# A change to a kernel

A Trainium2 kernel in raw Bass. Each change is traced through the code before it is run; then its result is given, and at the end why.

## The inputs

From the reference program:

~~~python
D_MODEL = 1024
BATCH = 1
SEQ = 256
DEPTH = 1
DEC_BATCH = 8
DEC_SEQ = 8
PAST_LEN = 2048
PAGE_SIZE = 128
HEAD_DIM = 64
N_ATTN_HEADS = 12
D_ATTN = N_ATTN_HEADS * HEAD_DIM
D_CONV = D_MODEL - D_ATTN
CONV_WIDTH = 3
BRANCHES = ((128, 1), (512, 4), (2048, 16))
W_MAX = 2048
Q_BLOCK = 128
NUM_BUCKETS = 32
MAX_DISTANCE = 2048
N_EXPERTS = 32
TOP_K = 4
D_FF = D_MODEL
SWIGLU_LIMIT = 7.0
SWIGLU_ALPHA = 1.702
EXPERT_BLOCK = 128
DEEPNORM_ALPHA = (2 * DEPTH) ** 0.25
DEEPNORM_BETA = (8 * DEPTH) ** -0.25
LN_EPS = 1e-5
RMS_EPS = 1e-6
NEG_INF = -1e30
D_IN = 3 * D_ATTN + 3 * D_CONV
SPLITS = [D_ATTN, 2 * D_ATTN, 3 * D_ATTN, 3 * D_ATTN + D_CONV, 3 * D_ATTN + 2 * D_CONV]
kernel_name = 'hymba_dilated_conv_moe_step'
_drawn_inputs = setup_inputs
def setup_inputs(seed: int = 0) -> dict:
    key = jax.random.key(seed)
    ks = jax.random.split(key, 32)
    f32 = jnp.float32
    def nrm(k, shape, s):
        return s * jax.random.normal(k, shape, f32)
    n_keep = min(W_MAX, PAST_LEN)
    dm = D_MODEL
    return {
        'x_prompt': nrm(ks[0], (BATCH, SEQ, dm), 1.0),
        'x_sample': nrm(ks[1], (DEC_BATCH, DEC_SEQ, dm), 1.0),
        'cache_k': nrm(ks[2], (DEPTH, DEC_BATCH, n_keep, N_ATTN_HEADS, HEAD_DIM), 1.0),
        'cache_v': nrm(ks[3], (DEPTH, DEC_BATCH, n_keep, N_ATTN_HEADS, HEAD_DIM), 1.0),
        'state_conv': nrm(ks[4], (DEPTH, DEC_BATCH, CONV_WIDTH - 1, D_CONV), 1.0),
        'c_prompt': nrm(ks[5], (BATCH, dm), 1.0),
        'c_sample': nrm(ks[6], (DEC_BATCH, dm), 1.0),
        'w_ada': nrm(ks[7], (DEPTH, dm, 6 * dm), 0.2 * dm ** -0.5),
        'b_ada': nrm(ks[8], (DEPTH, 6 * dm), 0.01),
        'w_in': nrm(ks[9], (DEPTH, dm, D_IN), dm ** -0.5),
        'conv_w': nrm(ks[10], (DEPTH, CONV_WIDTH, D_CONV), CONV_WIDTH ** -0.5),
        'norm_attn_g': 1.0 + nrm(ks[11], (DEPTH, D_ATTN), 0.1),
        'norm_conv_g': 1.0 + nrm(ks[12], (DEPTH, D_CONV), 0.1),
        'w_o': nrm(ks[13], (DEPTH, dm, dm), DEEPNORM_BETA * dm ** -0.5),
        'ln1_g': 1.0 + nrm(ks[14], (DEPTH, dm), 0.1),
        'ln1_b': nrm(ks[15], (DEPTH, dm), 0.01),
        'rel_bias': nrm(ks[16], (NUM_BUCKETS, N_ATTN_HEADS), 0.5),
        'router_w': nrm(ks[17], (DEPTH, dm, N_EXPERTS), dm ** -0.5),
        'router_b': nrm(ks[18], (DEPTH, N_EXPERTS), 0.01),
        'w_up': nrm(ks[19], (DEPTH, N_EXPERTS, dm, 2 * D_FF), dm ** -0.5),
        'b_up': nrm(ks[20], (DEPTH, N_EXPERTS, 2 * D_FF), 0.01),
        'w_down': nrm(ks[21], (DEPTH, N_EXPERTS, D_FF, dm), DEEPNORM_BETA * D_FF ** -0.5),
        'b_down': nrm(ks[22], (DEPTH, N_EXPERTS, dm), 0.01),
        'ln2_g': 1.0 + nrm(ks[23], (DEPTH, dm), 0.1),
        'ln2_b': nrm(ks[24], (DEPTH, dm), 0.01),
    }
def setup_inputs(seed=0):
    import zlib
    import numpy as np
    out = dict(_drawn_inputs(seed))
    spreads = {}
    factors = {'router_b': 2.753, 'b_up': 8.0, 'b_down': 8.0, 'ln2_b': 5.71}
    for name, (base, spread) in spreads.items():
        noise = np.random.default_rng([zlib.crc32(name.encode()), seed]).standard_normal(out[name].shape)
        drawn = base * np.exp(spread * noise) if base else spread * noise
        out[name] = __import__('jax').numpy.asarray(drawn.astype(out[name].dtype))
    for name, factor in factors.items():
        out[name] = (out[name] * factor).astype(out[name].dtype)
    return out
~~~

## The kernel

This version passes the check below. Parts that the changes do not touch are left out, as marked.

~~~python
import concourse.bass as bass
from concourse import mybir
from contextlib import ExitStack
D = 1024
KC = D // 128
NE = 32
FF = 1024
HEADS, HD = 12, 64
DA, DC = HEADS * HD, 256
AC, CC = DA // 128, DC // 128
SEQ, NB, NS = 256, 8, 8
NTOK = SEQ + NB * NS
PAST = 2048
REC, OLD = 512, 768
KB = (REC + OLD) // 128
NCACHE = REC + OLD
WIN = 2 * NB * NS - NS
SB = NCACHE + WIN
TILES = [(0, 128), (128, 128), (256, 64)]
ALPHA = 2.0 ** 0.25
LN_EPS, RMS_EPS = 1e-5, 1e-6
MAIN, EXTRA = 64, 32
# ... lines 23 to 29 stand in the diff
AX = mybir.AxisListType
CONSTS = {}
def lay_consts():
    at = 0
# ... lines 34 to 38 left out
class Chain:
    def __init__(self, eng, sem):
        self.eng, self.sem, self.n, self.before, self.off = eng, sem, 0, 0, 0
    def __call__(self, ins):
        ins.then_inc(self.sem, 1)
        self.n += 1
        self.eng.wait_ge(self.sem, self.n + self.off)
# ... lines 46 to 51 left out
        self.before = turns * self.per + self.before
        self.off = self.before
def layer_kernel(nc, t, out, scratch, vectors):
    ctx = ExitStack()
    with ctx:
        def sem(name):
# ... lines 58 to 60 left out
        ps = ctx.enter_context(nc.psum_tensor("ps", [128, 4096], F32))
        def view(at, *dims):
            n = 1
            for d in dims:
                n *= d
            assert at + n <= TOTAL, (at, n)
            v = arena[:, at:at + n]
            if len(dims) == 2:
                v = v.rearrange("p (a b) -> p a b", a=dims[0])
            elif len(dims) == 3:
                v = v.rearrange("p (a b c) -> p a b c", a=dims[0], b=dims[1])
            return v
        def bank(b, a=0, z=512):
            return ps[:, 512 * b + a:512 * b + z]
        W = 0
        up_w = view(W, KC, 2 * FF)
        dn_w = view(W + KC * 2 * FF, KC, D)
        SLOTS, SLOT = 6, 4096
# ... lines 79 to 81 left out
        k_sb = view(KX, KB, DA)
        VX = KX + KB * DA
# ... lines 84 to 90 stand in the diff
        ada_sb = view(P, 3, 512)
        P += 1536
        rows_t = view(P, 2, 32); P += 64
        g_attn = view(P, 8); P += 8
# ... lines 95 to 101 left out
        gate_t = view(P, 3, ITEMS + 1); P += 3 * (ITEMS + 1)
        mask_t = view(P, 3, NE); P += 96
        lg = view(P, NE); P += NE
        ex = view(P, NE); P += NE
        flag_f = z_nat[:, 0:ITEMS + 2]
        flag_i = view(P, ITEMS + 2).bitcast(I32); P += ITEMS + 2
        cnt = view(P, NE); P += NE
        st = view(P, 96); P += 96
# ... lines 110 to 115 stand in the diff
        R5 = R4 + 6144
        R6 = R5 + 1316 + 640
        assert R6 + 1920 <= TOTAL, R6 + 1920
        ident = consts[:, 0:128]
        tri = consts[:, 128:256]
        iota = consts[:, 256:384]
# ... lines 122 to 132 left out
        mod_p = view(W + 18 * D, 3, D)
        mod_s = view(W + 21 * D, 3, D)
        p_bias = view(R2, HEADS, 256)
        pt_sb = view(R2, KB + 1, 96)
        qbd = view(R2 + (KB + 1) * 96, AC, 32)
        o_mask = view(R2 + (KB + 1) * 96 + AC * 32, 256)
        u2 = view(R2, 3, D)
        u_t = view(R3, KC, NTOK)
# ... lines 141 to 148 left out
        acc = view(R3, 3, D)
# ... lines 150 to 159 left out
        q_t = view(R4, AC, NTOK)
        k_t = view(R4 + 1920, AC, NTOK)
        v_nat = view(R4 + 3840, 3, DA)
# ... lines 163 to 167 left out
        ln1 = [view(R5, D), view(W + 16 * D, D)]
# ... lines 169 to 172 left out
        sel = view(R4 + 3072, 3, CAP)
# ... lines 174 to 185 left out
        bd_sb = view(R5 + 2 * D, D)
        gt_sb = view(R5 + 3 * D, NTOK)
        rank_t = view(R5 + 3 * D + NTOK, 3, ITEMS + 1)
# ... lines 189 to 195 left out
        vec_out, mod_in, mod_late, x_late = sem("vec_out"), sem("mod_in"), sem("mod_late"), sem("x_late")
# ... lines 197 to 202 left out
        bup_in, bup_used, up_used, dn_used = map(sem, ("bup_in", "bup_used", "up_used", "dn_used"))
        const_in, c_in, rows_in, bada_in, bada_late, x_ready, tabc_in = map(
            sem, ("const_in", "c_in", "rows_in", "bada_in", "bada_late", "x_ready", "tabc_in"))
        zeroed, sig_done, c_ready, ct_done, ct_ready, rows_done, rows_ready = map(
            sem, ("zeroed", "sig_done", "c_ready", "ct_done", "ct_ready", "rows_done", "rows_ready"))
        xt_done, xt_copied, ada_ready, adat_done, u_ready = map(
            sem, ("xt_done", "xt_copied", "ada_ready", "adat_done", "u_ready"))
        tab_done, tab_ready, scr_out, hb_in, pb_done, pb_ready = map(
            sem, ("tab_done", "tab_ready", "scr_out", "hb_in", "pb_done", "pb_ready"))
        proj_done, proj_act, proj_dve = map(sem, ("proj_done", "proj_act", "proj_dve"))
        kn_done, kn_dve, kn_act, zl_ready, zn_done, zn_ready = map(
            sem, ("kn_done", "kn_dve", "kn_act", "zl_ready", "zn_done", "zn_ready"))
        out_kv, out_y = sem("out_kv"), sem("out_y")
        sb_done, sb_ready, bsel_ready = sem("sb_done"), sem("sb_ready"), sem("bsel_ready")
        ps_done, pmax_ready, pexp_ready, pnorm_ready, pt_done, pt_copied, pv_done, po_copied = map(
            sem, ("ps_done", "pmax_ready", "pexp_ready", "pnorm_ready", "pt_done", "pt_copied", "pv_done", "po_copied"))
        qbd_ready, kt_done, kt_dve, kt_act, s_done, s_max, s_exp, st_done, st_act, st_dve = map(
            sem, ("qbd_ready", "kt_done", "kt_dve", "kt_act", "s_done", "s_max", "s_exp", "st_done", "st_act", "st_dve"))
        v_used, sv_done, om_ready, so_done, so_copied = map(
            sem, ("v_used", "sv_done", "om_ready", "so_done", "so_copied"))
        tail_in, sq_ready, og_ready, ss_done, var_ready, sd_ready, wo_done = map(
# ... lines 224 to 231 stand in the diff
        ga_done, xn_ready, gathered_turned_done, xe_ready, selt_done, selt_ready, sc_done, sc_added = map(
            sem, ("ga_done", "xn_ready", "gathered_turned_done", "xe_ready", "selt_done", "selt_ready", "sc_done", "sc_added"))
        g2_done, y_done = sem("g2_done"), sem("y_done")
        ch_v, ch_end = sem("vector_chain"), sem("vector_chain_at_the_end")
        UNITS = [("q", c, 128 * c, "act") for c in range(AC)]
# ... lines 237 to 240 left out
        for c in range(CC):
            UNITS += [("C", c, 3 * DA + DC + 128 * c, "act"), ("h", c, 3 * DA + 2 * DC + 128 * c, "dve")]
# ... lines 243 to 248 stand in the diff
        LAG = 4
        KN_AT = {12: 0, 13: 1, 14: 2}
# ... lines 251 to 253 left out
        def unit_bank(u):
            return u % PB if u < LATE else 6 + u % 2
# ... lines 256 to 258 left out
        KEYS_FROM = 12
        def first_keys(s):
            at = 4 * (s - KEYS_FROM)
# ... lines 262 to 272 left out
        def _(sp):
            sp.dma_start(consts, t["consts"]).then_inc(const_in, 16)
            for n, what in enumerate(RING):
# ... lines 276 to 278 left out
                if n == 2:
                    for j in range(4):
                        src = t["b_ada"].rearrange("o (m j c) -> j o m c", m=3, j=4)[j]
# ... lines 282 to 285 left out
                if what[0] == "ada":
                    _, m, kp = what
                    src, dst = wada_d[:, 2 * kp:2 * kp + 2, 2048 * m:2048 * m + 2048], ring_ada[n % SLOTS]
                else:
                    src, dst = win_d[:, :, 512 * what[1]:512 * what[1] + 512], ring_in_w[n % SLOTS]
# ... lines 291 to 315 left out
            def load_keys(cache, b, before):
                for half in range(2):
                    sp.wait_ge(kt_done, before * 18 + AC * half + AC)
                    load_low(cache, k_sb, b, half, k_low_in[half])
                sp.wait_ge(kt_done, before * 18 + 3 * AC)
# ... lines 321 to 329 left out
            for b in range(1, NB - 1):
                load_values(slice(b, b + 1), b)
                if b < NB - 2:
                    load_keys(ck, slice(b + 2, b + 3), b + 1)
            def load_expert(e, slot_free):
                if slot_free is not None:
                    sp.wait_ge(bup_used, slot_free)
# ... lines 337 to 356 stand in the diff
            sp.wait_ge(so_copied, NB)
# ... lines 358 to 370 stand in the diff
                load_expert(e, i)
# ... lines 372 to 385 left out
        def _(pool):
            pool.wait_ge(tab_ready, 1)
            pool.dma_start(scratch, tab_sb[0:HEADS, :]).then_inc(scr_out, 16)
            pool.wait_ge(scr_out, 16)
            pool.wait_ge(ring_in[4], 16)
            pool.dma_start(hb, bass.AP(scratch.tensor, 0, [[1, 128], [384, HEADS], [1, 256]])).then_inc(hb_in, 16)
# ... lines 392 to 397 left out
            pool.dma_start(out[3][0, 0].rearrange("(a p) h e -> p a (h e)", p=128), v_nat[:, 0:2, :]).then_inc(out_kv, 16)
            pool.dma_start(out[6][0].rearrange("b s h e -> (b s) (h e)"), v_nat[0:64, 2, :]).then_inc(out_kv, 16)
# ... lines 400 to 403 left out
            for j in range(4):
# ... lines 405 to 417 stand in the diff
        @block.scalar
        def _(act):
# ... lines 420 to 426 left out
            act.dma_start(g_rows[0:AC, :], t["norm_attn_g"].rearrange("o (c p) -> (o c) p", p=128)).then_inc(rows_in, 16)
# ... lines 428 to 437 left out
            for j in range(4):
                src = t["b_ada"].rearrange("o (m j c) -> j o m c", m=3, j=4)[j]
                act.dma_start(b_rows[32 * j:32 * j + 32, 1:3], src[:, 1:3].to_broadcast([32, 2, 512])).then_inc(bada_late, 16)
            def act_keys(tt):
                n = TILES[tt][1]
                act.wait_ge(kn_done, tt + 1)
                nc.scalar.copy(k_nat[0:n, tt, 512:DA], bank(7)[0:n, 0:256]).then_inc(kn_act, 1)
            def act_unit(u):
                kind, c, _, _ = UNITS[u]
                act.wait_ge(proj_done, u + 1)
                src = bank(unit_bank(u))
                if kind == "q":
                    ins = nc.scalar.mul(q_t[:, c, :], src[:, 0:NTOK], HD ** -0.5)
                elif kind == "C":
# ... lines 452 to 457 stand in the diff
                ins.then_inc(proj_act, 1)
# ... lines 459 to 463 left out
            act.sem_inc(kt_act, 1)
            def act_turned(kt, b, chunks=(1, 3, 5)):
                for c in chunks:
                    w = 512 if kt < 2 else 256
                    act.wait_ge(kt_done, b * 18 + kt * AC + c + 1)
                    nc.scalar.copy(kt_sb[:, c, 512 * kt:512 * kt + w], bank(key_bank(kt * AC + c), 0, w)).then_inc(kt_act, 1)
            def act_first_turned(n):
# ... lines 471 to 473 left out
                nc.scalar.copy(kt_sb[:, c, 512 * kt:512 * kt + w], bank(first_key_bank(n), 0, w)).then_inc(kt_act, 1)
            for s in range(HEADS + LAG + 1):
# ... lines 476 to 492 left out
                u, half = late_unit(s)
# ... lines 494 to 498 left out
            def act_norm(g):
                act.wait_ge(var_ready, 2 * g + 1)
                nc.scalar.activation(norm_rep[g], norm_rep[g], ACT.Sqrt).then_inc(sd_ready, 1)
            def act_batch(b, more):
# ... lines 503 to 510 left out
                nc.scalar.copy(pt_sb[:, 0:5, :], bank(5, 0, 480).rearrange("p (a b) -> p a b", a=5)).then_inc(st_act, 1)
# ... lines 512 to 515 left out
            def act_root(tt):
# ... lines 517 to 519 left out
            def act_turn(tt):
                n = TILES[tt][1]
                for h in range(2):
                    act.wait_ge(u2t_done, 2 * tt + h + 1)
                    nc.scalar.copy(u2_t[:, 4 * h:4 * h + 4, 0:n],
                                   bank(6 + h).rearrange("p (a b) -> p a b", a=4)[:, :, 0:n]).then_inc(u2t_ready, 1)
            def act_exp(tt):
# ... lines 527 to 536 stand in the diff
                for v in reversed(range(blocks)):
                    w = 256 if v else 512
                    ins = nc.scalar.copy(xe_nat[:, v, 0:w], bank(4 + v, 0, w))
                ins.then_inc(xn_ready, 1)
# ... lines 541 to 549 stand in the diff
                def sigmoid(v):
                    act.wait_ge(g_ready[v], i + 1)
# ... lines 552 to 554 left out
                def turned(v):
                    act.wait_ge(at_done[v], i + 1)
                    w = 256 if v else 512
                    nc.scalar.copy(a_t[:, v, 0:w], bank(2 * v, 0, w)).then_inc(at_ready[v], 1)
# ... lines 559 to 561 left out
                with act.Else():
                    act.sem_inc(sig_ready[1], 1)
# ... lines 564 to 575 left out
                with act.If(now_b > 0):
                    output_free()
                    for j in range(4):
                        at = 64 * (j // 2)
# ... lines 580 to 594 left out
        def _(dve):
# ... lines 596 to 618 left out
            src = bank(3).rearrange("p (a b) -> p a b", a=4)
# ... lines 620 to 632 left out
            for kc in range(2):
                for q in range(4):
                    cols = bias_sel[32 * q:32 * q + 32, kc, 4 * kc + q:96:NS]
# ... lines 636 to 638 left out
            v_.tensor_copy(tab_sb[0:HEADS, :], bank(6, 0, 384)[0:HEADS]).then_inc(tab_ready, 1)
# ... lines 640 to 643 left out
            def dve_unit(u):
                kind, c, _, _ = UNITS[u]
                dve.wait_ge(proj_done, u + 1)
                src = bank(unit_bank(u))
                if kind == "k":
                    v_.tensor_copy(k_t[:, c, :], src[:, 0:NTOK]).then_inc(proj_dve, 1)
# ... lines 650 to 653 left out
                elif kind == "h":
                    dve.wait_ge(proj_act, copied(u - 1))
                    v_.tensor_tensor(z_p[:, c, 2:SEQ + 2], src[:, 0:SEQ], c_gate[:, c, 0:SEQ], ALU.mult)
# ... lines 657 to 662 stand in the diff
                ins.then_inc(proj_dve, 1)
            for u in range(LATE):
# ... lines 665 to 681 left out
            dve.sem_inc(kt_dve, 1)
# ... lines 683 to 693 left out
            for s in range(HEADS + LAG + 1):
# ... lines 695 to 712 left out
                u, half = late_unit(s)
# ... lines 714 to 733 left out
            def scale(g):
# ... lines 735 to 741 left out
                ins.then_inc(og_ready, 1)
            dve.wait_ge(proj_act, len([w for w in UNITS if w[3] == "act"]))
            for c in range(CC):
# ... lines 745 to 749 left out
                for w in (1, 2):
                    v_.scalar_tensor_tensor(cp, z_p[:, c, w:SEQ + w], wc[:, w:w + 1], cp, ALU.mult, ALU.add)
                    V(v_.scalar_tensor_tensor(cs, zs[:, :, w:w + 8], wc[:, w:w + 1], cs, ALU.mult, ALU.add))
# ... lines 753 to 758 stand in the diff
            rec = ps[0:96, 0:REC].rearrange("p (l m h) -> p h l m", l=4, h=4)
            v_.tensor_copy(low[:, :, 0:96].rearrange("p i (r a) -> p i r a", r=6), old)
            for h in range(2):
                v_.tensor_copy(low[:, 4 * h:4 * h + 4, 96:128], rec[:, h])
            for r in range(2):
                v_.tensor_copy(s_bias[0:96, 1024 + 128 * r:1152 + 128 * r].rearrange("p (m h l) -> p h l m", h=2, l=2),
# ... lines 765 to 781 stand in the diff
                               bank(7, 352, 400).rearrange("p (r g t) -> p g r t", r=2, g=3)).then_inc(so_copied, 1)
            def mask_output(b):
# ... lines 784 to 786 left out
            def residual_sums(tt):
                n = TILES[tt][1]
                m, mod = mix[0:n, tt % 2, :], mod_p if tt < 2 else mod_s
                dve.wait_ge(mod_in, 16)
                dve.wait_ge(wo_done, tt + 1)
# ... lines 792 to 794 left out
                else:
                    dve.wait_ge(mod_late, 128)
                    for h in range(2):
# ... lines 798 to 804 stand in the diff
                V(v_.scalar_tensor_tensor(x_t, x_t, ALPHA, m, ALU.mult, ALU.add))
                norm_sums(V, v_, x_t, n, st, 50 + 4 * tt, var_ready)
            def fold_norm(mod, n):
                part = mix[0:n, 1, :]
                V(v_.scalar_tensor_tensor(part, mod[0:n, 2, :], 1.0, ln1[1][0:n, :], ALU.add, ALU.mult))
                V(v_.tensor_tensor(mod[0:n, 1, :], mod[0:n, 1, :], part, ALU.add))
                V(v_.scalar_tensor_tensor(mod[0:n, 2, :], mod[0:n, 2, :], 1.0, ln1[0][0:n, :], ALU.add, ALU.mult))
# ... lines 812 to 818 left out
            def modulate(tt):
# ... lines 820 to 823 left out
                dve.sem_inc(u2_ready, 1)
            def keep_rows(tt):
                n, mv = TILES[tt][1], 50 + 4 * tt
                x_t = x1[0:n, tt, :]
                V(v_.scalar_tensor_tensor(x_t, x_t, st[0:n, mv:mv + 1], ln1[0][0:n, :], ALU.subtract, ALU.mult))
                V(v_.scalar_tensor_tensor(x_t, x_t, st[0:n, mv + 2:mv + 3], ln1[1][0:n, :], ALU.mult, ALU.add))
            def residual(tt):
# ... lines 831 to 833 left out
            def dve_batch(b, first, more):
                dve.wait_ge(s_done, b + 1)
                at = b * -NS + SB - 64
                v_.scalar_tensor_tensor(prob[0:96, NCACHE:NCACHE + 64], ps[0:96, NCACHE:NCACHE + 64], 1.0,
                                        s_bias[0:96, bass.ds(at, 64)], ALU.mult, ALU.add)
                V(v_.tensor_tensor_reduce(prob[0:96, 0:NCACHE], ps[0:96, 0:NCACHE], s_bias[0:96, 0:NCACHE], 1.0, -3e38,
                                          ALU.add, ALU.max, st[0:96, 12:13]))
# ... lines 841 to 868 stand in the diff
                V.enter(b - 1, 3)
                dve_batch(b, False, True)
# ... lines 871 to 883 stand in the diff
            dve.wait_ge(out_kv, 96)
# ... lines 885 to 887 left out
            scale(1)
# ... lines 889 to 895 stand in the diff
                V(v_.tensor_copy(idx_f[0:n, :], idx_u[0:n, :]))
                mk = mask_t[0:n, tt, :]
                V(v_.tensor_scalar(mk, iota[0:n, 0:NE], idx_f[0:n, 0:1], None, ALU.is_equal))
# ... lines 899 to 901 left out
                V(v_.tensor_tensor_reduce(ex[0:n, :], ex[0:n, :], mk, 1.0, 0.0, ALU.mult, ALU.add, st[0:n, 41:42]))
                V(v_.reciprocal(st[0:n, 41:42], st[0:n, 41:42]))
                V(v_.tensor_scalar(gate_t[0:n, tt, 0:ITEMS].rearrange("p (r e) -> p r e", r=ROUNDS),
# ... lines 905 to 921 stand in the diff
            ranks(0)
            ranks(1)
            dve.wait_ge(rank_done, 2)
            ranks(2)
            dve.wait_ge(cleared, 1)
# ... lines 927 to 938 stand in the diff
                n = TILES[tt][1]
                for h in range(2):
                    ins = v_.tensor_tensor(acc[0:n, tt, 512 * h:512 * h + 512], acc[0:n, tt, 512 * h:512 * h + 512],
                                           bank(banks[h])[0:n], ALU.add)
                return ins
            choose(0, "sel").then_inc(sel_ready, 1)
# ... lines 945 to 950 left out
            for r in range(2, ROUNDS):
                V(v_.tensor_scalar(st[0:1, 46:47], st[0:1, 44:45], CAP * r + 0.5, float(NE), ALU.is_gt, ALU.mult))
                V(v_.tensor_tensor(st[0:1, 45:46], st[0:1, 45:46], st[0:1, 46:47], ALU.add))
            V(v_.tensor_scalar(flag_f[0:1, 0:1], st[0:1, 45:46], float(NE), None, ALU.add))
# ... lines 955 to 970 stand in the diff
                V.enter(i, 4)
                now_b = dve.value_load(flag_i[0:1, bass.ds(i + 1, 1)], min_val=0, max_val=1)
                next_b = dve.value_load(flag_i[0:1, bass.ds(i + 2, 1)], min_val=0, max_val=1)
                dve.wait_ge(ga_done, i + 1)
                choose(i + 1, "sel").then_inc(sel_ready, 1)
# ... lines 976 to 989 left out
                with dve.Else():
                    dve.sem_inc(ch_v, 2)
# ... lines 992 to 1005 left out
            def finish(tt):
# ... lines 1007 to 1009 left out
                at = 512 * (0, 6, 4)[tt]
# ... lines 1011 to 1023 left out
        def _(pe):
            mm = nc.tensor.matmul
# ... lines 1026 to 1066 left out
            def project(u, ks):
                kind, c, col, _ = UNITS[u]
                n = RING.index(("win", col // 512))
                w, col = ring_in_w[n % SLOTS], col % 512
                for k in ks:
                    if u == 0:
# ... lines 1073 to 1080 stand in the diff
                if ks[-1] == KC - 1:
                    ins.then_inc(proj_done, 1)
# ... lines 1083 to 1153 left out
            for s in range(HEADS + LAG + 1):
                if s < HEADS:
                    c, lo = s // 2, 64 * (s % 2)
# ... lines 1157 to 1161 left out
                if LAG <= s < HEADS + LAG:
                    h = s - LAG
                    c, lo = h // 2, 64 * (h % 2)
# ... lines 1165 to 1181 left out
                u, half = late_unit(s)
# ... lines 1183 to 1222 left out
            def output(tt, h, cs):
                a, n = TILES[tt]
                for c in cs:
                    lhs = o_t[:, c, a:a + n] if c < AC else y_c[:, c - AC, a:a + n]
                    ins = mm(bank(2 * tt + h)[0:n], lhs, wo_sb[:, c, 512 * h:512 * h + 512],
                             start=c == 0, stop=c == KC - 1)
                return ins
            def output_sample():
                a, n = TILES[2]
                for c in range(KC):
                    lhs = o_t[:, c, a:a + n] if c < AC else y_c[:, c - AC, a:a + n]
                    for h in range(2):
                        ins = mm(bank(4)[64 * h:64 * h + 64], lhs, wo_sb[:, c, 512 * h:512 * h + 512],
                                 start=c == 0, stop=c == KC - 1)
                ins.then_inc(wo_done, 1)
# ... lines 1238 to 1289 left out
            output(0, 1, range(KC)).then_inc(wo_done, 1)
# ... lines 1291 to 1293 left out
            def router(tt):
                n = TILES[tt][1]
                pe.wait_ge(u2_ready, tt + 1)
                for h in range(2):
                    for c in range(4):
                        ins = turn(bank(6 + h, 128 * c, 128 * c + n),
# ... lines 1300 to 1316 stand in the diff
                n = TILES[tt][1]
                rank_ps = bank(3, NE * tt, NE * tt + NE) if tt < 2 else bank(2, 0, NE)
                for s in parts:
# ... lines 1320 to 1325 left out
            ranks(1, (0, 1)).then_inc(rank_done, 1)
# ... lines 1327 to 1334 left out
            counts(2).then_inc(rank_done, 1)
# ... lines 1336 to 1377 left out
            pe.sem_inc(selt_done, 1)
            pe.wait_ge(u2_ready, 3)
            pe.wait_ge(sel_ready, 1)
            gather(2)
            pe.wait_ge(route_ready, 1)
# ... lines 1383 to 1388 stand in the diff
                next_b = pe.value_load(flag_i[0:1, bass.ds(i + 2, 1)], min_val=0, max_val=1)
                pe.wait_ge(xe_ready, i + 1)
                pe.wait_ge(bup_in, i * 32 + 32)
                def up_bias(v):
                    for part in range(2):
                        for h in range(2):
                            row = b_up[0:1, FF * part + 512 * h:FF * part + 512 * h + 512]
                            if v:
                                at = 64 * part + 32 * h
# ... lines 1398 to 1404 left out
                def up_main(k):
                    at = 128 * (k % 4) + 64 * (k // 4)
# ... lines 1407 to 1412 left out
                def up_extra(k):
                    at = 128 * (k % 2) + 32 * (k // 2)
                    for part in range(2):
                        for h in range(2):
                            col = 64 * part + 32 * h
# ... lines 1418 to 1475 left out
                def down_main(kk):
                    at = 128 * (kk % 4) + 64 * (kk // 4)
# ... lines 1478 to 1481 left out
                def down_extra(kk):
                    at = 64 * (kk % 4) + 32 * (kk // 4)
# ... lines 1484 to 1538 left out
        ins = v_.bn_stats(st[0:n, 20 + 6 * h:26 + 6 * h], x[:, 512 * h:512 * h + 512])
# ... lines 1540 to 1553 left out
def shape_constants():
# ... lines 1555 to 1568 left out
    for name, m in (("ident", p == c), ("tri", p < c), ("iota", np.broadcast_to(c, (128, 128))),
                    ("ones", np.ones((128, 128))), ("rep_p", (p % 32 == 0) & (c >= 0)),
                    ("rep_s", p % 32 == 1 + c[:, 0:64] // NS)):
        at, n = CONSTS[name]
# ... lines 1573 to 1578 left out
    part = np.arange(128)
# ... lines 1580 to 1595 left out
    col = np.arange(24)[None, :]
# ... lines 1597 to 1611 left out
    vectors = nc.dram_tensor("adaln_vectors", (1 + NB, 2 * 2048), F32, kind="Internal").ap()
# ... lines 1613 to 1615 left out
~~~

## The check

Each version is built for the chip and then run in the instruction-level simulator with its race detector on. The run must end, and the outputs must be finite and agree with the reference within bounds. A version can fail by a data race, a semaphore race, a deadlock, NaN or inf, wrong values, a read of memory that it has not written, or a refusal by the build. The simulator fills memory that was never written with NaN and refuses most reads of bytes that still belong to an earlier tile.

## Change 1, to the kernel above

~~~diff
--- before.py
+++ after.py
@@ -23,7 +23,6 @@
 CAP = MAIN + EXTRA
 ROUNDS = 4
 ITEMS = ROUNDS * NE
-FAR = 1000.0
 F32, I32, U32 = mybir.dt.float32, mybir.dt.int32, mybir.dt.uint32
 ALU = mybir.AluOpType
 ACT = mybir.ActivationFunctionType
@@ -84,7 +83,8 @@
         v_sb = view(VX, KB, DA)
         KTX = VX + KB * DA
         kt_sb = view(KTX, AC, NCACHE)
-        assert KTX + AC * NCACHE <= 24576
+        MX = KTX + AC * NCACHE
+        assert MX <= 24576
         P = 24576
         consts = view(P, NCONST)
         P += NCONST
@@ -110,6 +110,7 @@
         idx_u = view(P, 8).bitcast(U32); P += 8
         idx_f = view(P, 8); P += 8
         lead = view(P, 8); P += 8
+        place = view(P, 128); P += 128
         R1, R2 = P, P + 3072
         R3 = R2 + 3072
         R4 = R3 + 8192
@@ -224,8 +225,8 @@
             sem, ("tail_in", "sq_ready", "og_ready", "ss_done", "var_ready", "sd_ready", "wo_done"))
         u2_ready, u2t_done, u2t_ready, lg_done, neg_ready, ex_ready, masks_ready = map(
             sem, ("u2_ready", "u2t_done", "u2t_ready", "lg_done", "neg_ready", "ex_ready", "masks_ready"))
-        rank_done, route_ready, gt_done, gt_ready, acc_ready, late_in, ln2_in, cleared, x1_kept = map(
-            sem, ("rank_done", "route_ready", "gt_done", "gt_ready", "acc_ready", "late_in", "ln2_in", "cleared", "x1_kept"))
+        rank_done, route_ready, gt_done, gt_ready, acc_ready, late_in, ln2_in, cleared, x1_kept, ln1_in = map(
+            sem, ("rank_done", "route_ready", "gt_done", "gt_ready", "acc_ready", "late_in", "ln2_in", "cleared", "x1_kept", "ln1_in"))
         sel_ready, selg_ready, y_ready = sem("sel_ready"), sem("selg_ready"), sem("y_ready")
         g_ready, sig_ready, a_ready, at_done, at_ready = (
             [sem(f"{name}_{v}") for v in "ab"] for name in ("g_ready", "sig_ready", "a_ready", "at_done", "at_ready"))
@@ -243,6 +244,7 @@
         VW = {0: 512, 1: 256}
         PB = 4
         ADA_BANK = (0, 4, 5)
+        LOGITS = (5, 0, 4)
         RING = [("ada", 0, kp) for kp in range(4)] + [("win", 0), ("win", 1), ("win", 2)]
         RING += [("ada", 1, 0), ("ada", 1, 1), ("ada", 1, 2), ("win", 3), ("ada", 1, 3), ("ada", 2, 0), ("ada", 2, 1),
                  ("win", 4), ("ada", 2, 2), ("ada", 2, 3), ("win", 5)]
@@ -337,20 +339,20 @@
                 for at in (0, 64):
                     sp.dma_start(b_up[at:at + 1, :], t["b_up"][0, bass.ds(e, 1), :]).then_inc(bup_in, 16)
             sp.wait_ge(og_ready, 1)
-            sp.dma_start(ln1[0], t["ln1_g"][0:1, :].to_broadcast([128, D])).then_inc(tail_in, 16)
+            sp.dma_start(ln1[0], t["ln1_g"][0:1, :].to_broadcast([128, D])).then_inc(ln1_in, 16)
             sp.wait_ge(vec_out, 64)
             sp.wait_ge(s_done, NB)
-            sp.dma_start(ln1[1], t["ln1_b"][0:1, :].to_broadcast([128, D])).then_inc(tail_in, 16)
+            sp.dma_start(ln1[1], t["ln1_b"][0:1, :].to_broadcast([128, D])).then_inc(ln1_in, 16)
             sp.dma_start(mod_p, vectors[0:1, 0:3 * D].to_broadcast([128, 3 * D]).rearrange("p (a b) -> p a b", a=3)
                          ).then_inc(mod_in, 16)
-            for b in range(NB):
-                src = vectors[1 + b:2 + b, 0:3 * D].to_broadcast([NS, 3 * D]).rearrange("p (a b) -> p a b", a=3)
-                sp.dma_start(mod_s[NS * b:NS * b + NS], src).then_inc(mod_late, 16)
             sp.wait_ge(s_max, NB + 1)
             sp.dma_start(x1[:, 0, :], t["x_prompt"][0, 0:128, :]).then_inc(tail_in, 16)
             load_values(slice(NB - 1, NB), NB - 1)
             sp.wait_ge(st_done, 3 * NB)
             sp.dma_start(x1[:, 1, :], t["x_prompt"][0, 128:256, :]).then_inc(x_late, 16)
+            for b in range(NB):
+                src = vectors[1 + b:2 + b, 0:3 * D].to_broadcast([NS, 3 * D]).rearrange("p (a b) -> p a b", a=3)
+                sp.dma_start(mod_s[NS * b:NS * b + NS], src).then_inc(mod_late, 16)
             sp.wait_ge(v_used, NB)
             for k in range(4):
                 sp.dma_start(up_w[:, k, :], wup_d[0, k]).then_inc(up_in[k], 16)
@@ -358,13 +360,14 @@
             sp.dma_start(x1[0:64, 2, :], t["x_sample"].rearrange("b s d -> (b s) d")).then_inc(x_late, 16)
             for k in range(4, KC):
                 sp.dma_start(up_w[:, k, :], wup_d[0, k]).then_inc(up_in[k], 16)
+            sp.wait_ge(wo_done, 3)
+            load_expert(0, None)
             sp.wait_ge(u2_ready, 3)
             for m in (1, 2, 3, 0):
                 if m == 0:
                     sp.wait_ge(x1_kept, 1)
                 sp.dma_start(dn_w[:, 2 * m:2 * m + 2, :], wdn_d[0, m]).then_inc(dn_in[m], 16)
             sp.wait_ge(route_ready, 1)
-            load_expert(0, None)
             items = sp.value_load(flag_i[0:1, 0:1], min_val=NE, max_val=ITEMS)
             with sp.Fori(1, items) as i:
                 e = i % NE
@@ -405,13 +408,12 @@
                 pool.dma_start(vectors.rearrange("r (m j c) -> j r m c", m=2, j=4)[j],
                                ada_sb[32 * j:32 * j + 1 + NB, 1:3, :]).then_inc(vec_out, 16)
             pool.wait_ge(out_kv, 96)
-            pool.wait_ge(og_ready, 2)
+            pool.wait_ge(wo_done, 3)
+            nc.gpsimd.memset(acc, 0.0).then_inc(acc_ready, 1)
+            pool.dma_start(bd_sb[0:NE, :], t["b_down"][0]).then_inc(late_in, 16)
             nc.gpsimd.memset(y_sb, 0.0)
+            pool.wait_ge(u2_ready, 3)
             nc.gpsimd.memset(sel_t, 0.0).then_inc(cleared, 1)
-            pool.wait_ge(wo_done, 3)
-            pool.dma_start(bd_sb[0:NE, :], t["b_down"][0]).then_inc(late_in, 16)
-            pool.wait_ge(sel_ready, 1)
-            nc.gpsimd.memset(acc, 0.0).then_inc(acc_ready, 1)
             pool.wait_ge(x1_kept, 1)
             for a, name in enumerate(("ln2_g", "ln2_b")):
                 pool.dma_start(ln2[a], t[name][0:1, :].to_broadcast([128, D])).then_inc(ln2_in, 16)
@@ -452,6 +454,9 @@
                     ins = nc.scalar.copy(c_gate[:, c, :], src[:, 0:NTOK])
                 elif kind == "B":
                     ins = nc.scalar.copy(y_c[:, c, :], src[:, 0:NTOK])
+                elif c[0] == 2:
+                    for part in range(2):
+                        ins = nc.scalar.copy(v_nat[0:64, 2, 256 * part:256 * part + 256], src[64 * part:64 * part + 64, 0:256])
                 else:
                     n = TILES[c[0]][1]
                     ins = nc.scalar.copy(v_nat[0:n, c[0], 0:512], src[0:n, 0:512])
@@ -527,10 +532,12 @@
                 n = TILES[tt][1]
                 act.wait_ge(neg_ready, tt + 1)
                 nc.scalar.activation(ex[0:n, :], lg[0:n, :], ACT.Exp, bias=st[0:n, 40:41]).then_inc(ex_ready, 1)
-            for step, tt in ((act_root, 0), (act_norm, 1), (act_turn, 0), (act_root, 1), (act_exp, 0), (act_turn, 1),
-                             (act_root, 2), (act_exp, 1), (act_turn, 2), (act_exp, 2)):
+            for step, tt in ((act_root, 0), (act_norm, 1), (act_root, 1), (act_turn, 0), (act_root, 2), (act_turn, 1),
+                             (act_exp, 0), (act_turn, 2), (act_exp, 1), (act_exp, 2)):
                 step(tt)
             act.wait_ge(route_ready, 1)
+            for counted_from_one in (y_ready, selt_ready):
+                act.sem_inc(counted_from_one, 1)
             items = act.value_load(flag_i[0:1, 0:1], min_val=NE, max_val=ITEMS)
             def gathered(blocks, turn_no):
                 act.wait_ge(ga_done, turn_no)
@@ -541,9 +548,6 @@
             gathered(2, 1)
             act.wait_ge(gt_done, 1)
             nc.scalar.copy(gt_sb[0:NE, :], bank(6, 0, NTOK)[0:NE]).then_inc(gt_ready, 1)
-            act.wait_ge(gt_ready, 1)
-            for counted_from_one in (y_ready, selt_ready):
-                act.sem_inc(counted_from_one, 1)
             with act.Fori(0, items) as i:
                 now_b = act.value_load(flag_i[0:1, bass.ds(i + 1, 1)], min_val=0, max_val=1)
                 next_b = act.value_load(flag_i[0:1, bass.ds(i + 2, 1)], min_val=0, max_val=1)
@@ -657,6 +661,10 @@
                     ins = v_.tensor_tensor(z_s[:, c, :].rearrange("p (b t) -> p b t", b=NB)[:, :, 2:10],
                                            src[:, SEQ:NTOK].rearrange("p (b t) -> p b t", b=NB),
                                            c_gate[:, c, SEQ:NTOK].rearrange("p (b t) -> p b t", b=NB), ALU.mult)
+                elif c[0] == 2:
+                    for part in range(2):
+                        at = 512 + 128 * part
+                        ins = v_.tensor_copy(v_nat[0:64, 2, at:at + 128], src[64 * part:64 * part + 64, 0:128])
                 else:
                     n = TILES[c[0]][1]
                     ins = v_.tensor_copy(v_nat[0:n, c[0], 512:DA], src[0:n, 0:256])
@@ -753,6 +761,19 @@
                 V(v_.tensor_tensor(y_c[:, c, :], y_c[:, c, :], c_gate[:, c, :], ALU.mult))
             dve.wait_ge(po_copied, AC)
             squares(0)
+            dve.wait_ge(pt_done, HEADS)
+            V(v_.memset(qbd, 0.0))
+            v_.memset(gate_t[:, :, ITEMS:ITEMS + 1], 0.0)
+            V(v_.tensor_scalar(place, iota, 1.0, None, ALU.add))
+            V(v_.memset(place[:, CAP:128], -0.5))
+            def queries(cols):
+                for par in range(2):
+                    for half in range(2):
+                        lo = 16 * par + 8 * half
+                        ins = v_.tensor_copy(qbd[64 * half:64 * half + 64, par:AC:2, lo:lo + 8],
+                                             q_t[64 * half:64 * half + 64, par:AC:2, cols])
+                ins.then_inc(qbd_ready, 1)
+            queries(slice(SEQ, SEQ + NS))
             dve.wait_ge(sb_done, 1)
             low = s_bias[0:96, 0:1024].rearrange("p (i m) -> p i m", i=8)
             old = ps[0:96, REC:NCACHE].rearrange("p (r i a) -> p i r a", r=6, i=8)
@@ -765,17 +786,8 @@
                                rec[:, 2:4, r:4:2, :])
             V(v_.tensor_copy(s_bias[0:96, NCACHE:SB], ps[0:96, NCACHE:SB]))
             dve.sem_inc(sb_ready, 1)
+            dve.sem_inc(s_max, 1)
             mean_squares(0)
-            dve.wait_ge(pt_done, HEADS)
-            V(v_.memset(qbd, 0.0))
-            dve.sem_inc(s_max, 1)
-            def queries(cols):
-                for par in range(2):
-                    for half in range(2):
-                        lo = 16 * par + 8 * half
-                        ins = v_.tensor_copy(qbd[64 * half:64 * half + 64, par:AC:2, lo:lo + 8],
-                                             q_t[64 * half:64 * half + 64, par:AC:2, cols])
-                ins.then_inc(qbd_ready, 1)
             def keep_output(b):
                 dve.wait_ge(so_done, b + 1)
                 v_.tensor_copy(o_t.rearrange("p (g r) t -> p g r t", r=2)[:, :, :, bass.ds(b * NS + SEQ, NS)],
@@ -798,7 +810,7 @@
                         ins = v_.scalar_tensor_tensor(m[:, 512 * h:512 * h + 512], mod[0:n, 0, 512 * h:512 * h + 512], 1.0,
                                                       bank(4)[64 * h:64 * h + 64], ALU.add, ALU.mult)
                     V(ins)
-                dve.wait_ge(tail_in, 48)
+                dve.wait_ge(tail_in, 16)
                 if tt:
                     dve.wait_ge(x_late, 32)
                 x_t = x1[0:n, tt, :]
@@ -841,28 +853,25 @@
                 V(v_.tensor_reduce(st[0:96, 13:14], prob[0:96, NCACHE:NCACHE + 64], AX.X, ALU.max))
                 v_.tensor_scalar(st[0:96, 14:15], st[0:96, 12:13], st[0:96, 13:14], -1.0, ALU.max, ALU.mult
                                  ).then_inc(s_max, 1)
-                if more:
+                if more and not first:
                     queries(bass.ds(b * NS + SEQ + NS, NS))
                 if not first:
                     mask_output(b - 1)
                 if more:
                     dve_turned(0, b + 1)
-                else:
-                    dve.wait_ge(mod_in, 16)
-                    dve.wait_ge(tail_in, 48)
-                    fold_norm(mod_p, 128)
                 if not first:
                     keep_output(b - 1)
                 if more:
                     dve_turned(1, b + 1)
                     dve_turned(2, b + 1)
+                if first:
+                    queries(slice(SEQ + NS, SEQ + 2 * NS))
                 dve.wait_ge(st_done, b * 3 + 2)
                 v_.tensor_copy(pt_sb[:, 5:10, :], bank(6, 0, 480).rearrange("p (a b) -> p a b", a=5)).then_inc(st_dve, 1)
                 dve.wait_ge(st_done, b * 3 + 3)
                 v_.tensor_copy(pt_sb[0:64, KB, :], bank(7, 256, 352)[0:64]).then_inc(st_dve, 1)
                 dve.wait_ge(s_exp, b + 1)
                 V(v_.reciprocal(st[0:96, 17:18], st[0:96, 15:16]))
-            queries(slice(SEQ, SEQ + NS))
             dve_batch(0, True, True)
             inverse_roots(0)
             with dve.Fori(1, NB - 1) as b:
@@ -871,13 +880,15 @@
             V.leave(NB - 2)
             scale(0)
             dve_batch(NB - 1, False, False)
-            dve.wait_ge(mod_late, 128)
-            fold_norm(mod_s, 64)
+            dve.wait_ge(ln1_in, 32)
+            dve.wait_ge(mod_in, 16)
+            fold_norm(mod_p, 128)
             residual_sums(0)
             residual_norm(0)
             mask_output(NB - 1)
             modulate(0)
-            keep_rows(0)
+            dve.wait_ge(mod_late, 128)
+            fold_norm(mod_s, 64)
             keep_output(NB - 1)
             dve.wait_ge(so_copied, NB)
             dve.wait_ge(po_copied, AC)
@@ -889,7 +900,7 @@
             def route(tt):
                 n = TILES[tt][1]
                 dve.wait_ge(lg_done, tt + 1)
-                V(v_.tensor_copy(lg[0:n, :], bank(5, NE * tt, NE * tt + NE)[0:n]))
+                V(v_.tensor_copy(lg[0:n, :], bank(LOGITS[tt], 0, NE)[0:n]))
                 V(v_.max(lead[0:n, :], lg[0:n, :]))
                 v_.tensor_scalar(st[0:n, 40:41], lead[0:n, 0:1], -1.0, None, ALU.mult).then_inc(neg_ready, 1)
                 V(v_.max_index(idx_u[0:n, :], lead[0:n, :], lg[0:n, :]))
@@ -905,17 +916,15 @@
                                    ex[0:n, :].unsqueeze(1).to_broadcast([n, ROUNDS, NE]), st[0:n, 41:42], None, ALU.mult))
             def ranks(tt):
                 n, rank_ps = TILES[tt][1], bank(3, NE * tt, NE * tt + NE) if tt < 2 else bank(2, 0, NE)
-                mk, rk = mask_t[0:n, tt, :], rank_t[0:n, tt, :]
-                V(v_.scalar_tensor_tensor(rk[:, 0:NE], rank_ps[0:n], FAR, mk, ALU.add, ALU.mult))
-                V(v_.tensor_scalar(rk[:, 0:NE], rk[:, 0:NE], -FAR, None, ALU.add))
+                V(v_.scalar_tensor_tensor(rank_t[0:n, tt, 0:NE], rank_ps[0:n], 1.0, mask_t[0:n, tt, :], ALU.add, ALU.mult))
+            def later_rounds(tt):
+                n, rk = TILES[tt][1], rank_t[0:TILES[tt][1], tt, :]
                 for r in range(1, ROUNDS):
                     v_.tensor_scalar(rk[:, NE * r:NE * r + NE], rk[:, 0:NE], -float(CAP) * r, None, ALU.add)
-                V(v_.memset(rk[:, ITEMS:ITEMS + 1], -FAR))
-            for step, tt in ((residual, 1), (route, 0), (residual, 2), (route, 1)):
+                V(v_.memset(rk[:, ITEMS:ITEMS + 1], 0.0))
+            for step, tt in ((residual, 1), (residual, 2), (route, 0), (route, 1)):
                 step(tt)
             dve.sem_inc(masks_ready, 1)
-            v_.memset(gate_t[:, :, ITEMS:ITEMS + 1], 0.0)
-            V(v_.memset(iota[:, CAP:128], -0.5))
             route(2)
             dve.sem_inc(masks_ready, 1)
             dve.wait_ge(rank_done, 1)
@@ -927,12 +936,12 @@
             def choose(i, which):
                 for tt, (_, n) in enumerate(TILES):
                     if which == "sel":
-                        ins = v_.tensor_scalar(sel[0:n, tt, :], iota[0:n, 0:CAP], rank_t[0:n, tt, bass.ds(i, 1)], None,
+                        ins = v_.tensor_scalar(sel[0:n, tt, :], place[0:n, 0:CAP], rank_t[0:n, tt, bass.ds(i, 1)], None,
                                                ALU.is_equal)
                     else:
                         ins = v_.tensor_scalar(
                             sel_g[0:n, tt].rearrange("p (v d) s -> p v d s", v=2),
-                            iota[0:n, :].rearrange("p (v s) -> p v s", v=2).unsqueeze(2).to_broadcast([n, 2, 2, 64]),
+                            place[0:n, :].rearrange("p (v s) -> p v s", v=2).unsqueeze(2).to_broadcast([n, 2, 2, 64]),
                             rank_t[0:n, tt, bass.ds(i, 1)], gate_t[0:n, tt, bass.ds(i, 1)], ALU.is_equal, ALU.mult)
                 return ins
             def add_back(tt, banks):
@@ -955,16 +964,19 @@
             V(v_.tensor_copy(flag_i[0:1, :], flag_f[0:1, :]))
             dve.sem_inc(sc_added, 1)
             dve.sem_inc(route_ready, 1)
+            for tt in range(3):
+                later_rounds(tt)
+            keep_rows(0)
+            keep_rows(1)
             def gathered_turned(blocks, turn_no):
                 dve.wait_ge(gathered_turned_done, turn_no)
                 for v in range(blocks):
                     w = 256 if v else 512
                     ins = v_.tensor_copy(xe_t[:, v, 0:w], bank(1 + 2 * v, 0, w))
                 ins.then_inc(xe_ready, 1)
-            keep_rows(1)
+            gathered_turned(2, 1)
             keep_rows(2)
             dve.sem_inc(x1_kept, 1)
-            gathered_turned(2, 1)
             dve.wait_ge(acc_ready, 1)
             items = dve.value_load(flag_i[0:1, 0:1], min_val=NE, max_val=ITEMS)
             with dve.Fori(0, items) as i:
@@ -1073,8 +1085,11 @@
                         pe.wait_ge(u_ready, k + 1)
                     if kind == "v":
                         (a, m), cols = TILES[c[0]], VW[c[1]]
-                        ins = mm(bank(unit_bank(u))[0:m, 0:cols], u_t[:, k, a:a + m], w[:, k, col:col + cols],
-                                 start=k == 0, stop=k == KC - 1)
+                        parts = 128 // m
+                        for part in range(parts):
+                            z = cols // parts
+                            ins = mm(bank(unit_bank(u))[m * part:m * part + m, 0:z], u_t[:, k, a:a + m],
+                                     w[:, k, col + z * part:col + z * part + z], start=k == 0, stop=k == KC - 1)
                     else:
                         ins = mm(bank(unit_bank(u))[:, 0:NTOK], w[:, k, col:col + 128], u_t[:, k, :],
                                  start=k == 0, stop=k == KC - 1)
@@ -1300,17 +1315,17 @@
                                    u2[0:n, tt, 128 * (4 * h + c):128 * (4 * h + c) + 128], n)
                     ins.then_inc(u2t_done, 1)
                 pe.wait_ge(u2t_ready, 2 * tt + 2)
-                lg_ps = bank(5, NE * tt, NE * tt + NE)[0:n]
+                lg_ps = bank(LOGITS[tt], 0, NE)[0:n]
                 for k in range(KC):
                     mm(lg_ps, u2_t[:, k, 0:n], rw_sb[:, k, :], start=k == 0, stop=False)
                 mm(lg_ps, ones[0:1, 0:n], rb_sb[0:1, :], start=False, stop=True).then_inc(lg_done, 1)
-            output(1, 1, range(4))
+            output(1, 1, range(2))
             sums_of_squares(1)
-            output(1, 1, range(4, KC)).then_inc(wo_done, 1)
+            output(1, 1, range(2, KC)).then_inc(wo_done, 1)
+            pe.wait_ge(og_ready, 2)
+            output_sample()
             pe.wait_ge(var_ready, 3)
             router(0)
-            pe.wait_ge(og_ready, 2)
-            output_sample()
             router(1)
             router(2)
             def ranks(tt, parts):
@@ -1383,6 +1398,7 @@
             items = pe.value_load(flag_i[0:1, 0:1], min_val=NE, max_val=ITEMS)
             turn_gathered(2, 1)
             turn_gates()
+            pe.wait_ge(gt_ready, 1)
             with pe.Fori(0, items) as i:
                 now_b = pe.value_load(flag_i[0:1, bass.ds(i + 1, 1)], min_val=0, max_val=1)
                 last_b = pe.value_load(flag_i[0:1, bass.ds(i, 1)], min_val=0, max_val=ITEMS)
~~~

### Trace

**Step 1. The hunks in order.**
- `FAR` goes. `MX` is named, used only in an assert. `place` (128 words) enters the P region and shifts R1..R6.
- `ln1_in` is new. `LOGITS = (5, 0, 4)` gives one bank per tile.
- SP: ln1 loads count on `ln1_in`; `mod_s` loads move behind `st_done` 24; `load_expert(0)` moves behind `wo_done` 3.
- Pool: `acc`, `bd_sb` and `y_sb` behind `wo_done` 3; `sel_t` behind `u2_ready` 3.
- ACT/DVE/PE: V units of tile 2 are split over partition halves.
- ACT: steps reordered; `y_ready` and `selt_ready` increments earlier; PE gains `wait_ge(gt_ready, 1)`.
- DVE: `qbd`, `place`, the `gate_t` column and the first `queries` earlier; `s_max` increment before `mean_squares(0)`; `tail_in` 48 becomes 16; folds, `keep_rows` and later rounds move; ranks become one-based.
- PE: sums of squares earlier, `output_sample` before `router(0)`.

**Step 2. Space.** `place` costs 512 bytes. The printed guard `assert R6 + 1920 <= TOTAL` uses `TOTAL` and `NCONST`, whose values are left out, as are some P views. From R1 the layout takes 3072+3072+8192+6144+1956+1920 = 24356 words. With the 24576 below P that is 48932 words, or 195728 bytes, before the P region. The printed P views and named constants add about 3269 words (13076 bytes): 208804 of about 212992. Hidden views take some of the remaining 4188 bytes. The sum cannot be completed, so a small risk stays.

**Step 3. Split V projection.** Tile 2 has m=64, so parts=2. With cols=512, z=256: part 0 writes partitions 0:64 and part 1 writes 64:128, columns 0:256 of one bank. Does the second `start` erase the first group? The Trainium skill's PSUM page has `first_mm` clear the bank over only the quadrants written: quadrants 0-1 and 2-3 are disjoint. ACT reassembles columns 0:256 and 256:512. With cols=256, z=128, and DVE writes 512:640 and 640:768. All 768 columns are covered. For m=128, parts=1 gives the old instruction. Only the last copy increments, on a strict FIFO engine, and the unit still increments once.

**Step 4. One-based ranks.** A chosen token holds rank+1, an unchosen one 0. `place` is 1..96, then -0.5. Round 0: rank 0 gives 1, slot 0; rank 95 gives 96, slot 95; rank 96 gives 97, no match. Round 1 subtracts 96: rank 96 gives 1. Round 3: rank 288 gives 1; rank 319 gives 32. Unchosen values are 0, -96, -192, -288, never -0.5 nor 1..96. Column `ITEMS` holds 0.0, no match. `route` needs `iota[0:n, 0:NE]`, which is now never altered. `place` is written by two chained instructions before any `choose`. `choose(0, "sel")` reads column 0, written by `ranks`; the columns from 32 are written by `later_rounds` before the DVE loop. No reader precedes its writer.

**Step 5. Early `qbd`.** Could `wait_ge(pt_done, HEADS)` before `sb_done` deadlock? `po_copied` at AC is awaited just above, and those outputs need every head's turned probabilities, so the wait is already met. Could `memset(qbd)` destroy `bias_sel` before the PE's bias product? `bias_sel` is filled before the head loop, while `p_bias` at R2..R2+3072 covers `qbd` (R2+1056..R2+1248) and is live in that loop. The two therefore cannot share. Score writes to banks 0-2 remain behind `s_max`, incremented after the chained `s_bias` copy.
`qbd_ready` reaches 1 initially, then one per batch but the last. In batch 0 the second `queries` follows `dve_turned(2, 1)`. It still comes after `s_done` 1, so it overwrites no operand in use. A cycle would need the PE to wait `qbd_ready` 2 before turning key block 2; those PE lines are left out.

**Step 6. `mean_squares(0)` after `s_max`.** Can the PE overwrite its bank once released? Scores fill columns 0:1344, banks 0-2. The bank of the sums is in omitted lines. This cannot be settled.

**Step 7. Tail loads.** `tail_in` has one printed increment left, x1[0], and the wait is 16. `ln1_in` gets 32 and is awaited before `fold_norm(mod_p)`. `mod_late` gets 8×16=128, awaited before `fold_norm(mod_s)`. SP reaches those loads after `st_done` 24; DVE has posted every `st_dve` by then, so nothing is circular. `mod_s` is 21504..24576, apart from `v_sb`, which ends by 16896, and its kt reader ended at `s_done` 8. `dn_w` parts 1-3 wait `u2_ready` 3; part 0, over `ln1[1]`, waits `x1_kept`, still after all three `keep_rows`.

**Step 8. Step orders.** DVE runs residual 1, residual 2, route 0. PE issues `wo_done` 2, waits `og_ready` 2, issues `wo_done` 3, then routes. `og_ready` 2 implies `var_ready` 3 through norm 1. ACT: root 0 (var 2), norm 1 (3), root 1 (4), turn 0, root 2 (5), turn 1, exp 0, turn 2, exp 1, exp 2. The `sd_ready` sequence is unchanged. Residual 2 needs only `wo_done` 3 and root 2; turn 0 needs `router(0)`, which needs `u2_ready` 1. Turn 2 needs router 2's transposes, which need no route result. Every wait advances.

**Step 9. Logit banks.** Bank 0 was last read by `residual_sums(0)`; router 1 waits `u2_ready` 2. Bank 4 was read by residual 2; router 2 waits `u2_ready` 3. Gather writes banks 4 and 5 only after `sel_ready`, which follows `route(2)`. Printed ranks use banks 3 and 2. The bank of `counts` is not shown.

**Step 10. Early clears and bias row.** `acc` is at R3, whose 8192 words equal `wo_sb`'s KC·D; its placement there is an inference. Previously u2 turning and `mix` were live before the sample output finished, so they could not be inside `wo_sb`; `wo_done` 3 then releases `acc`. `y_sb` gets a stronger gate. `b_up` now loads before `u2_ready` 3; its address is left out, so its overlap with tail buffers is unsettled. `v_nat` is safe through `out_kv` 96 before `scale(1)`.

**Step 11. Loop prelude.** ACT's early `y_ready` and `selt_ready` no longer certify that bank 6 is drained. The added PE `wait_ge(gt_ready, 1)` after `turn_gates()` does. ACT's gate copy needs only `gt_done`, so there is no cycle. Loop chain counts (3 and 4) are unchanged by the moved code.

**Step 12. Forecast.** No printed line yields a fault. The riskiest new access that is visible is logits and gate banks reused by the PE, closed by `u2_ready`, `sel_ready` and the new `gt_ready` wait. Left open, among other points, are the `b_up` address, the bank of `mean_squares(0)`, and space. A pass is expected.

Verdict before the run: it passes the check (chance of passing: 75 in 100).

### Result

The version passed the check. It also gave the right result on a Trainium2 chip.

## Why change 1 passed

A near version failed with a data race:

~~~text
PsumBankConflict: PSUM bank conflict (core 0): DVE READ(ps) and the earlier PE WRITE(ps) both use PSUM bank 5, partitions 0-31, and nothing orders them: the earlier instruction is PE instruction #1613 and engine DVE is only synchronized with PE instructions through #1597.
Prior Instruction I-3099 :  PE Matmult out=[dt.float32@ps_set+2592:[[4096, 128], [1, 32]]] in=[dt.float32@arena_set+27404:[[53200, 128], [1, 32]], dt.float32@arena_set+47029:[[53200, 128], [1, 128]]] start_tensor_calc=False stop_tensor_calc=False tile_size=(128, 128) tile_position=(0, 0) 
[cut]
~~~

From that version to this one:

~~~diff
--- before.py
+++ after.py
@@ -245,4 +245,5 @@
         PB = 4
         ADA_BANK = (0, 4, 5)
+        LOGITS = (5, 0, 4)
         RING = [("ada", 0, kp) for kp in range(4)] + [("win", 0), ("win", 1), ("win", 2)]
         RING += [("ada", 1, 0), ("ada", 1, 1), ("ada", 1, 2), ("win", 3), ("ada", 1, 3), ("ada", 2, 0), ("ada", 2, 1),
@@ -900,5 +901,5 @@
                 n = TILES[tt][1]
                 dve.wait_ge(lg_done, tt + 1)
-                V(v_.tensor_copy(lg[0:n, :], bank(5, NE * tt, NE * tt + NE)[0:n]))
+                V(v_.tensor_copy(lg[0:n, :], bank(LOGITS[tt], 0, NE)[0:n]))
                 V(v_.max(lead[0:n, :], lg[0:n, :]))
                 v_.tensor_scalar(st[0:n, 40:41], lead[0:n, 0:1], -1.0, None, ALU.mult).then_inc(neg_ready, 1)
@@ -1315,5 +1316,5 @@
                     ins.then_inc(u2t_done, 1)
                 pe.wait_ge(u2t_ready, 2 * tt + 2)
-                lg_ps = bank(5, NE * tt, NE * tt + NE)[0:n]
+                lg_ps = bank(LOGITS[tt], 0, NE)[0:n]
                 for k in range(KC):
                     mm(lg_ps, u2_t[:, k, 0:n], rw_sb[:, k, :], start=k == 0, stop=False)
~~~

The weakest place is the new ACT order. In the kernel before the change, tile 0's and tile 1's logits shared bank 5. `act_exp(0)` stood before `act_turn(1)` and waits `neg_ready`, which DVE posts after its chained copy of the logits. PE's next logits wait `u2t_ready` from that turn, so the copy came first. `act_exp(1)` before `act_turn(2)` did the same for the next pair. The change moves both turns ahead of those exps, and this protection goes.

The near version kept `bank(5, NE * tt, NE * tt + NE)`. Its message names a PE write at `ps_set+2592`, which is 5·512+32: tile 1's logits. The DVE read in bank 5 is likely `route(0)`'s copy of columns 0:32. Disjoint columns do not help. The PSUM page forbids two engines in the same bank and quadrant at once, and the message agrees.

`LOGITS = (5, 0, 4)` gives each tile its own bank. Bank 0's earlier reader, `residual_sums(0)`, is closed by PE's wait for `u2_ready` 2. Bank 4's reader, the sample residual, is closed by `u2_ready` 3. The deciding rule comes from the message and the skill page; the ordering comes from the code.

The trace in hindsight. Step 9 decided it: the old readers of banks 0 and 4 are closed. It never says that the ACT reorder in step 8 removed the `neg_ready` protection, which is why the banks had to differ.

Step 7, "DVE has posted every `st_dve` by then": false; its last `st_dve` itself waits for `st_done` 24. DVE needs none of those loads before it, so nothing is circular.

Step 8, "needs only `wo_done` 3 and root 2": false; `mod_late` 128, `x_late` 32, `mod_in` 16 and `tail_in` 16 are waited for too.

The pass settles the doubts on space (the message shows 53200 words, leaving 3996 bytes over 208804), `b_up` and `mean_squares(0)`. Steps 2, 5, 6, 9 and 10 rested partly on left-out lines or inference.

To carry over. When steps on one engine are reordered, find which waits indirectly kept PE from writing a PSUM bank that VectorE still reads, even at other columns, and check that separate banks or a new wait replace them.
